# A change to a kernel

A Trainium2 kernel in raw Bass. Each change is traced through the code before it is run; then its result is given, and at the end why.

## The inputs

From the reference program:

~~~python
D_MODEL = 1024
BATCH = 1
SEQ = 256
DEPTH = 2
GRID_W = 64
HEAD_DIM = 64
N_HEADS_TOTAL = D_MODEL // HEAD_DIM
GROUP_HEADS = N_HEADS_TOTAL // 4
GROUP_KV_HEADS = GROUP_HEADS // 2
GQA_GROUP = GROUP_HEADS // GROUP_KV_HEADS
MIX_WIDTH = 4 * GROUP_HEADS * HEAD_DIM
ROPE_THETA = 10000.0
NORM_EPS = 1e-6
Q_BLOCK = 128
NEG_INF = -1e30
NA_WIN_ROWS = 8
NA_WIN_COLS = 16
MLA_Q_RANK = D_MODEL // 4
MLA_KV_RANK = D_MODEL // 8
MLA_NOPE = HEAD_DIM
MLA_ROPE = HEAD_DIM // 2
MLA_V = HEAD_DIM
SW_WINDOW = 128
D_FF = 2816
CONV_W = 3
SPLIT_SIZES = (
    GROUP_HEADS * HEAD_DIM, GROUP_HEADS * HEAD_DIM, GROUP_HEADS * HEAD_DIM,
    MLA_Q_RANK, MLA_KV_RANK, MLA_ROPE,
    GROUP_HEADS * HEAD_DIM, GROUP_KV_HEADS * HEAD_DIM, GROUP_KV_HEADS * HEAD_DIM,
    GROUP_HEADS * HEAD_DIM, GROUP_KV_HEADS * HEAD_DIM, GROUP_KV_HEADS * HEAD_DIM,
)
IN_COLS = sum(SPLIT_SIZES)
HEAD_DIM_2 = D_MODEL // 16
SB_HEADS = 6
ML_HEADS = 6
SG_GROUPS = 4
IN_WIDTH = sum(IN_SIZES)
def setup_inputs(seed=0):
    out = dict(first_inputs(seed))
    for name, value in second_inputs(seed + 1).items():
        if name != "x":
            out[name + "_2"] = value
    return out
def setup_inputs(seed=0):
    import zlib
    import numpy as np
    out = dict(_drawn_inputs(seed))
    spreads = {}
    factors = {'mla_q_gain': 2.866,
     'ax_q_gain': 3.139,
     'ax_k_gain': 3.065,
     'sw_sink': 8.0,
     'conv_b': 4.167,
     'norm1_g_2': 4.338,
     'sb_qn_g_2': 8.0,
     'sb_kn_g_2': 8.0,
     'ml_conv_b_2': 8.0,
     'ml_i_b_2': 64.0,
     'sg_vn_g_2': 8.0,
     'sg_b_2': 8.0,
     'out_g_2': 5.346,
     'norm2_g_2': 8.0}
    for name, (base, spread) in spreads.items():
        noise = np.random.default_rng([zlib.crc32(name.encode()), seed]).standard_normal(out[name].shape)
        drawn = base * np.exp(spread * noise) if base else spread * noise
        out[name] = jnp.asarray(drawn.astype(out[name].dtype))
    for name, factor in factors.items():
        out[name] = (out[name] * factor).astype(out[name].dtype)
    return out
~~~

## The kernel

This version passes the check below. Parts that the changes do not touch are left out, as marked.

~~~python
from contextlib import ExitStack
import numpy as np
import concourse.bass as bass
from concourse import mybir
F32 = mybir.dt.float32
F32R = mybir.dt.float32r
BF16 = mybir.dt.bfloat16
U32 = mybir.dt.uint32
ALU = mybir.AluOpType
ACT = mybir.ActivationFunctionType
AX = mybir.AxisListType.X
P = 128
T = 256
NT = T // P
D = 1024
KD = D // P
L = 2
HD = 64
# ... lines 19 to 35 left out
NSET = 16
PH = 8
TOPK = 16
NKEY = 128
def plan_of(sizes):
    plan, at = {}, 0
    for name, width in sizes:
        plan[name] = (at, width)
        at += width
    return plan, at
CONST, NCONST = plan_of([("ident", P), ("iota", P), ("tril_t", P), ("suffix", P), ("ones", P)])
CONST1, NCONST1 = plan_of([("mask_na", 2 * T), ("mask_sw", 2 * T), ("cos_full", 2 * 32), ("sin_full", 2 * 32),
                           ("cos_mla", 2 * 16), ("sin_mla", 2 * 16), ("cos_row", 2 * 16), ("sin_row", 2 * 16),
                           ("cos_col", 2 * 16), ("sin_col", 2 * 16)])
CONST2, NCONST2 = plan_of([("strict01", 2 * T), ("strict_big", 2 * T), ("causal_big", 2 * T),
                           ("pick", NH6 * P)])
def build(nc, a, out, dbg=None, blocks=(1, 2)):
# ... lines 53 to 68 stand in the diff
        row_loaded = [nc.alloc_semaphore(f"row_loaded{s}") for s in range(SLOTS)]
        semaphores = {}
        numbers_used = set()
        def S(name):
            if name not in semaphores:
                semaphores[name] = nc.alloc_semaphore(name)
                numbers_used.add(semaphores[name].num)
            return semaphores[name]
        def clear_all():
            nums = sorted(numbers_used)
            assert nums == list(range(nums[0], nums[-1] + 1)), nums
            nc.all_engine_barrier(sems_to_clear=range(nums[0], nums[-1] + 1))
        def view(ap, *dims, off=0):
            return bass.AP(ap.tensor, ap.offset + off, [list(ap.ap[0])] + [list(d) for d in dims])
        EXTRA_AT = ARENA_N - max(NCONST1, NCONST2)
        def const(name, *dims, parts=P, off=0):
            for plan, base in ((CONST, None), (CONST1, EXTRA_AT), (CONST2, EXTRA_AT)):
                if name in plan:
                    at, width = plan[name]
                    ap = CON[0:parts, at:at + width] if base is None else ARENA[0:parts, base + at:base + at + width]
# ... lines 89 to 95 stand in the diff
            ap = arena(at, n)
# ... lines 97 to 107 stand in the diff
            mm(out_ap, w_lo, x_hi, start=False, stop=False, skip_group_check=True)
            return mm(out_ap, w_hi, x_lo, start=False, stop=stop, skip_group_check=True)
        with nc.Block() as b:
            @b.sync
            def _(sp):
                sp.dma_start(CON[:, :], a["consts"][:, :]).then_inc(S("set_up_loaded"), 16)
                sp.dma_start(X[:, :, :], a["x"][0].rearrange("(t p) d -> p t d", p=P)
                             ).then_inc(S("set_up_loaded"), 16)
                sp.dma_start(GAINS[:, :, :, :], a["norm_gains"]).then_inc(S("set_up_loaded"), 16)
                sp.wait_ge(S("set_up_loaded"), 48)
            @b.vector
            def _(dve):
                nc.vector.memset(ZERO[:, :], 0.0)
                nc.vector.memset(HALF[:, :], -0.5)
        def pool_rstd(pool, ss, scale, n):
            nc.gpsimd.tensor_scalar(ss, ss, scale, EPS, ALU.mult, ALU.add)
            pool.drain()
            shape = [c for _, c in list(ss.ap)[1:]]
            h = view(HALF[:, 0:n], *([(shape[1], shape[0]), (1, shape[1])] if len(shape) == 2 else [(1, n)]))
            return nc.gpsimd.tensor_tensor(ss, ss, h, ALU.pow)
        def norm_to_ht(tag, l, which, xn_at, junk_at, extra_loads=None, raw=None):
            xn = shaped(xn_at, NT, D)
            junk = shaped(junk_at, NT, D)
            ss = STAT[:, 0:NT]
            def gain(k):
                return GAINS[:, which, l, k:k + 1]
            with nc.Block() as b:
                if extra_loads:
                    @b.sync
                    def _(sp):
                        extra_loads(sp)
                @b.scalar
                def _(act):
                    for t in range(NT):
                        nc.scalar.activation(junk[:, t, :], X[:, t, :], ACT.Square,
                                             accum_out=ss[:, t:t + 1]).then_inc(S(tag + "_squares"), 1)
                    for k in range(KD):
# ... lines 145 to 147 left out
                        nc.scalar.mul(HT_HI[:, k, :], bank[k][:, 0:T], gain(k)).then_inc(S(tag + "_hi"), 1)
                @b.gpsimd
                def _(pool):
                    for t in range(NT):
                        pool.wait_ge(S(tag + "_squares"), t + 1)
                        pool_rstd(pool, ss[:, t:t + 1], 1.0 / D, 1).then_inc(S(tag + "_rstd"), 1)
# ... lines 154 to 166 left out
                def _(pe):
                    turn_all(pe, tag, xn)
        def turn_all(pe, tag, src):
            for t in range(NT):
                pe.wait_ge(S(tag + "_xn"), t + 1)
                for k in range(KD):
                    last = nc.tensor.transpose(bank[k][:, t * P:(t + 1) * P], src[:, t, k * P:(k + 1) * P], ident)
                    if t == NT - 1:
                        last.then_inc(S(tag + "_turned"), 1)
        PIECES, PIECE_N = 8, 2 * 512
        UNITS, UNIT_N = 8, 2 * 512
# ... lines 178 to 182 left out
        def linear(tag, w_view, raw_at, unit_at, chunks, dst_of, preloaded=0, extra_loads=None, extra_dve=None):
# ... lines 184 to 191 left out
            def raw(n):
                q = n // 2
                at = raw_at + (q % PIECES) * PIECE_N + (n % 2) * 512
                return arena(at, chunks[n // KD][2])
            def empty(eng, copy, who, c):
                mine = [m for m, (cc, _) in enumerate(fills) if cc == c and ("act", "dve")[m % 2] == who]
                if mine:
                    eng.wait_ge(S(tag + "_used"), KD * (c + 1))
                for m in mine:
# ... lines 201 to 206 left out
                    copy(to, frm).then_inc(S(f"{tag}_taken_{who}"), 1)
            with nc.Block() as b:
                @b.sync
                def _(sp):
                    if extra_loads:
                        extra_loads(sp)
                    for q in range(preloaded, n_units // 2):
                        if q >= PIECES:
                            sp.wait_ge(S(tag + "_lo"), 2 * (q - PIECES) + 2)
                        linear_load(sp, tag, w_view, raw_at, chunks, q)
                @b.scalar
                def _(act):
                    for n in range(n_units):
# ... lines 220 to 224 left out
                        nc.scalar.copy(unit(n)[0], raw(n)).then_inc(S(tag + "_hi"), 1)
# ... lines 226 to 260 left out
        def add_normed(tag, m, gain, gain_sem, junk, last_x_store=None):
            ss = STAT[:, 0:NT]
            with nc.Block() as b:
                @b.scalar
                def _(act):
                    for t in range(NT):
                        nc.scalar.activation(junk[:, t, :], m[:, t, :], ACT.Square,
                                             accum_out=ss[:, t:t + 1]).then_inc(S(tag + "_squares"), 1)
                @b.gpsimd
                def _(pool):
                    pool.wait_ge(S(tag + "_squares"), NT)
                    pool_rstd(pool, ss, 1.0 / D, NT).then_inc(S(tag + "_rstd"), 1)
# ... lines 273 to 293 left out
        def first_layer(l):
            Z_AT = 0
            RING_AT = Z_AT + NT * IN1
            UNIT_AT = RING_AT + PIECES * PIECE_N
            at = UNIT_AT + UNITS * UNIT_N
            def take(n):
                nonlocal at
                at += n
                assert at <= EXTRA_AT, at
                return at - n
# ... lines 304 to 334 left out
            def early_loads(sp):
                for q in range(PIECES):
                    linear_load(sp, "in1", w_in, RING_AT, in_chunks, q)
                sp.dma_start(ARENA[:, EXTRA_AT:EXTRA_AT + NCONST1], a["consts1"][:, :]).then_inc(S("prep_params"), 16)
# ... lines 339 to 347 left out
                sp.dma_start(arena(bias_at, 4 * NT * T), a["rpb_rows"][l, :, :]).then_inc(S("rpb_loaded"), 16)
# ... lines 349 to 370 left out
            with nc.Block() as b:
                @b.sync
                def _(sp):
                    for q in range(PIECES):
                        linear_load(sp, "out1", w_out, RING_AT, out_chunks, q)
                @b.scalar
                def _(act):
                    junk = shaped(mixed_at + 1600, 256)
                    for t in range(NT):
                        nc.scalar.activation(junk, z[:, t, B_CQ:B_CQ + 256], ACT.Square,
                                             accum_out=ssB[:, t:t + 1])
                        act.drain()
                        nc.scalar.activation(junk[:, 0:128], z[:, t, B_CKV:B_CKV + 128], ACT.Square,
                                             accum_out=ssB[:, 2 + t:3 + t])
# ... lines 385 to 522 left out
            with nc.Block() as b:
                @b.tensor
                def _(pe):
# ... lines 526 to 535 left out
                    def turn(h):
# ... lines 537 to 562 left out
                def _(dve):
                    def scaled(h):
# ... lines 565 to 570 left out
                        sc = scale_of[kind]
                        if kind in ("na", "sw"):
                            add = bias[:, i, :, :] if kind == "na" else const("mask_sw", (T, NT), (1, T))
# ... lines 574 to 612 left out
                def _(pool):
                    for h in range(NHD):
                        pool.wait_ge(S("att_recip"), h + 1)
                        nc.gpsimd.tensor_scalar(p_sb[:, h % 3, 1, :], p_sb[:, h % 3, 1, :], sums[:, h, 1:2], None,
                                                ALU.mult).then_inc(S("att_probs_pool"), 1)
# ... lines 618 to 679 left out
            with nc.Block() as b:
# ... lines 681 to 726 left out
                def _(act):
# ... lines 728 to 749 left out
                    def gelu(s, j):
                        act.wait_ge(S("conv_ready"), j)
                        nc.scalar.activation(ge[s], cc[s][:, 0, :], ACT.Gelu_apprx_tanh).then_inc(S("gelu_ready"), 1)
# ... lines 753 to 828 left out
        def second_layer(l):
            at = 0
            def take(n):
                nonlocal at
                at += n
                assert at <= EXTRA_AT, at
                return at - n
            z = shaped(take(NT * Z2), NT, Z2)
            RING_AT = take(PIECES * PIECE_N)
            UNIT_AT = take(UNITS * UNIT_N)
# ... lines 839 to 891 left out
            with nc.Block() as b:
                @b.sync
                def _(sp):
                    for q in range(PIECES):
                        linear_load(sp, "out2", w_out, RING_AT, out_chunks, q)
# ... lines 897 to 936 left out
                def _(dve):
# ... lines 938 to 977 left out
                    for g in range(6):
                        dve.wait_ge(S("sb_hi"), g + 1)
                        tt(sb_lo[:, g, :], bank[g % 4][:, 0:T], sb_hi[:, g, :], ALU.subtract).then_inc(S("sb_lo"), 1)
# ... lines 981 to 1016 left out
            with nc.Block() as b:
                @b.tensor
                def _(pe):
# ... lines 1020 to 1024 left out
                    def sb_scores(h):
                        if h >= 2:
                            pe.wait_ge(S("sb_scaled"), h - 1)
                        rows = slice((h % 2) * HD, (h % 2 + 1) * HD)
                        scores(bank[h % 2], sb_hi[rows, h // 2, :], sb_lo[rows, h // 2, :],
                               sb_hi[rows, 3 + h // 2, :], sb_lo[rows, 3 + h // 2, :]).then_inc(S("sb_scores"), 1)
                    def ml_scores(h):
# ... lines 1032 to 1038 left out
                        rows = slice((h % 2) * HD, (h % 2 + 1) * HD)
                        scores(bank[h % 2], HT_HI[rows, h // 2, :], HT_LO[rows, h // 2, :],
                               HT_HI[rows, 3 + h // 2, :], HT_LO[rows, 3 + h // 2, :]).then_inc(S("ml_scores"), 1)
# ... lines 1042 to 1082 left out
                def _(dve):
# ... lines 1084 to 1092 left out
                    def softplus(h):
                        dve.wait_ge(S("sb_log"), h + 1)
                        stt(lg[h], zs[h], 0.0, lg[h], ALU.max, ALU.add).then_inc(S("sb_softplus"), 1)
# ... lines 1096 to 1106 left out
                    for h in range(NH6):
# ... lines 1108 to 1117 left out
                        tt(lg[h], two(bank[2 + h % 2]), zs[h], ALU.subtract).then_inc(S("sb_arg"), 1)
# ... lines 1119 to 1157 left out
                def _(act):
# ... lines 1159 to 1174 left out
                    for h in range(NH6):
# ... lines 1176 to 1178 left out
                        nc.scalar.activation(sb_wt[h % 2], lg[h], ACT.Exp, scale=-1.0).then_inc(S("sb_weight"), 1)
# ... lines 1180 to 1183 left out
            with nc.Block() as b:
# ... lines 1185 to 1187 left out
                def _(act):
                    for t in range(NT):
                        nc.scalar.activation(sq16[:, t, :], ycat[:, t, :], ACT.Square).then_inc(S("y_squares"), 1)
                    for k in range(KD):
                        act.wait_ge(S("y_turned"), k + 1)
                        nc.scalar.mul(HT_HI[:, k, :], bank[k][:, 0:T], gain(k)).then_inc(S("y_hi"), 1)
                @b.vector
                def _(dve):
# ... lines 1196 to 1207 left out
                    for k in range(KD):
                        dve.wait_ge(S("y_hi"), k + 1)
                        nc.vector.scalar_tensor_tensor(HT_LO[:, k, :], bank[k][:, 0:T], gain(k), HT_HI[:, k, :],
                                                       ALU.mult, ALU.subtract)
                @b.gpsimd
                def _(pool):
                    for t in range(NT):
                        pool.wait_ge(S("y_sums"), t + 1)
                        pool_rstd(pool, ss16[:, 16 * t:16 * t + 16], 1.0 / HD, 16).then_inc(S("y_rstd"), 1)
                @b.tensor
                def _(pe):
                    turn_all(pe, "y", ycat)
            m = shaped(xn_at, NT, D)
            def add_x(dve):
                dve.wait_ge(S("out2_taken_act"), 2)
                dve.drain()
                nc.vector.tensor_tensor(X[:, :, :], X[:, :, :], m[:, :, :], ALU.add)
            linear("out2", w_out, RING_AT, UNIT_AT, out_chunks,
                   lambda kind, t, n0, w: m[:, t, n0:n0 + w], preloaded=PIECES, extra_dve=add_x)
            peer(l)
            clear_all()
# ... lines 1229 to 1524 stand in the diff
            for semaphore in semaphores.values():
                nc.release_semaphore(semaphore)
            semaphores.clear()
        if 2 in blocks:
            with nc.Fori(0, L) as l:
                second_layer(l)
        with nc.Block() as b:
            @b.sync
            def _(sp):
                sp.dma_start(out[0].rearrange("(t p) d -> p t d", p=P), X[:, :, :]).then_inc(S("stored"), 16)
                sp.wait_ge(S("stored"), 16)
def constants():
    c = [np.zeros((P, n), np.float32) for n in (NCONST, NCONST1, NCONST2)]
    def put(name, value):
        for array, plan in zip(c, (CONST, CONST1, CONST2)):
            if name in plan:
                at, width = plan[name]
# ... lines 1542 to 1552 left out
    before = tok[:, :, None] < keys
# ... lines 1554 to 1570 left out
def lay_out(i):
# ... lines 1572 to 1586 left out
    rows = np.stack([window[:, :, 7 - q:11 - q] for q in range(4)], axis=2)
# ... lines 1588 to 1620 left out
~~~

## The check

Each version is built for the chip and then run in the instruction-level simulator with its race detector on. The run must end, and the outputs must be finite and agree with the reference within bounds. A version can fail by a data race, a semaphore race, a deadlock, NaN or inf, wrong values, a read of memory that it has not written, or a refusal by the build. The simulator fills memory that was never written with NaN and refuses most reads of bytes that still belong to an earlier tile.

## Change 1, to the kernel above

~~~diff
--- before.py
+++ after.py
@@ -53,16 +53,15 @@
     with ExitStack() as ctx:
         sb = lambda name, shape, dt=F32: ctx.enter_context(nc.sbuf_tensor(name, shape, dt))
         X = sb("X", [P, NT, D])
-        HT_HI = sb("HT_HI", [P, KD, T], F32R)
-        HT_LO = sb("HT_LO", [P, KD, T], F32R)
         CON = sb("CON", [P, NCONST])
         ZERO = sb("ZERO", [P, 512], BF16)
         STAT = sb("STAT", [P, 192])
         HALF = sb("HALF", [P, 64])
         GAINS = sb("GAINS", [P, 5, L, KD])
         ARENA_N = 45824
+        HT_AT = ARENA_N
         arena_bytes = -(-nc.sbuf_base // 32) * 32
-        ARENA = sb("ARENA", [P, ARENA_N])
+        ARENA = sb("ARENA", [P, ARENA_N + 2 * KD * T])
         part_tensors = {}
         bank = [ctx.enter_context(nc.psum_tensor(f"bank{i}", [P, 512], F32)) for i in range(8)]
         SLOTS = 12
@@ -89,7 +88,7 @@
                     return view(ap, *dims, off=off) if dims else ap
         ident = const("ident")
         def arena(at, n, parts=P):
-            assert at + n <= ARENA_N, (at, n)
+            assert at + n <= ARENA_N + 2 * KD * T, (at, n)
             return ARENA[0:parts, at:at + n]
         def shaped(at, *shape):
             n = int(np.prod(shape))
@@ -97,11 +96,13 @@
             strides = [int(np.prod(shape[i + 1:])) for i in range(len(shape))]
             return view(ap, *zip(strides, shape))
         def parts(at, n):
-            assert at + n <= ARENA_N, (at, n)
+            assert at + n <= ARENA_N + 2 * KD * T, (at, n)
             if (at, n) not in part_tensors:
                 part_tensors[at, n] = nc.alloc_sbuf_tensor_at(f"PARTS{at}_{n}", [P, n], F32R,
                                                               offset=arena_bytes + 4 * at)
             return part_tensors[at, n][:, :]
+        HT_HI = view(parts(HT_AT, KD * T), (T, KD), (1, T))
+        HT_LO = view(parts(HT_AT + KD * T, KD * T), (T, KD), (1, T))
         def mm3(out_ap, w_hi, w_lo, x_hi, x_lo, start, stop):
             mm = nc.tensor.matmul
             mm(out_ap, w_hi, x_hi, start=start, stop=False, skip_group_check=True)
@@ -1229,296 +1230,292 @@
         def peer(l):
             QUAD = 4
             NPICK = PH * TOPK
-            ROW_AT = 0
-            slot = [arena(ROW_AT + s * 2 * D, 2 * D) for s in range(SLOTS)]
+            units = [(t, h) for t in range(NT) for h in range(PH)]
+            rows = [(t, h * TOPK + k) for t, h in units for k in range(TOPK)]
+            NQ = len(rows) // QUAD
+            PER_UNIT = TOPK // QUAD
+            AHEAD = 2
+            table = a["uv_rows"]
+            slot = [arena(s * 2 * D, 2 * D) for s in range(SLOTS)]
             at = SLOTS * 2 * D
             def take(n):
                 nonlocal at
                 at += n
                 assert at <= ARENA_N, at
                 return at - n
-            HT = shaped(take(KD * T), KD, T)
+            HT = shaped(HT_AT, KD, T)
             q_ring = [shaped(take(2 * T), 2, T) for _ in range(2)]
             wq_at = take(4 * 1024)
             keys_at = take(NSET * NKEY)
             keysT = shaped(keys_at, PH, 2, NKEY)
-            sc = [shaped(take(4 * NKEY), 2, NT, NKEY) for _ in range(2)]
-            rest = shaped(take(4 * NKEY), 2, NT, NKEY)
-            sv = shaped(take(64), 2, NT, TOPK)
-            siu = shaped(take(64), 2, NT, TOPK).bitcast(U32)
-            si = [shaped(take(64), 2, NT, TOPK) for _ in range(2)]
-            best = shaped(take(2 * T), NT, T)
-            rest2 = shaped(take(2 * T), NT, T)
-            bv = shaped(take(32), NT, TOPK)
-            bpu = shaped(take(32), NT, TOPK).bitcast(U32)
-            ku = shaped(take(64), 2, NT, TOPK).bitcast(U32)
-            kf = [shaped(take(64), 2, NT, TOPK) for _ in range(2)]
-            eq = [shaped(take(1024), 2, NT * TOPK, TOPK) for _ in range(2)]
-            idx = shaped(take(2 * NT * (PH + 1) * TOPK), 2, NT, PH + 1, TOPK)
-            gate = shaped(take(T), NT, PH, TOPK)
-            pad = arena(take(16), 1)
+            sc = [shaped(take(4 * NKEY), 2, NT, NKEY) for _ in range(PH)]
+            rest = shaped(take(2 * NKEY), 2, NKEY)
+            sv = shaped(take(2 * TOPK), 2, TOPK)
+            siu = shaped(take(2 * TOPK), 2, TOPK).bitcast(U32)
+            si = shaped(take(2 * TOPK), 2, TOPK)
+            best = arena(take(T), T)
+            rest2 = arena(take(T), T)
+            bv = arena(take(TOPK), TOPK)
+            bpu = arena(take(TOPK), TOPK).bitcast(U32)
+            ku = shaped(take(2 * TOPK), 2, TOPK).bitcast(U32)
+            kf = shaped(take(2 * TOPK), 2, TOPK)
+            eq = shaped(take(2 * TOPK * TOPK), 2, TOPK, TOPK)
+            idx = shaped(take(2 * TOPK), 2, TOPK)
+            number = arena(take(TOPK), TOPK)
+            gate = shaped(take(T), NT, NPICK)
+            gate_sum = arena(take(len(units)), len(units))
             xn_at = take(NT * D)
             xn = shaped(xn_at, NT, D)
-            number = shaped(take(T), NT, NPICK)
             picked = shaped(take(T), NT, NPICK).bitcast(U32)
             dots = shaped(take(T), NT, NPICK)
             gelu_dots = shaped(take(T), NT, NPICK)
             diag = [arena(take(P), P) for _ in range(2 * QUAD)]
             base = arena(take(16), 1)
-            gain_row = arena(ROW_AT, D)
-            junk = shaped(ROW_AT + D, NT, D)
-            def load_wq(sp, c, s):
+            gain_row = arena(0, D)
+            junk = shaped(D, NT, D)
+            ss = STAT[:, 0:NT]
+            def load_wq(sp, c):
+                s = c % 4
                 sp.dma_start(arena(wq_at + s * 1024, 1024), a["wq_tiles"][l, c, :, :]).then_inc(S(f"wq_loaded{s}"), 16)
-            ss = STAT[:, 0:NT]
+            def loads_a_layer(i):
+                return 16 * len(range(i % SLOTS, len(rows), SLOTS))
             with nc.Block() as b:
                 @b.sync
                 def _(sp):
                     sp.dma_start(gain_row, a["norm2_g_2"][bass.ds(l, 1), :].broadcast_to([P, D])
                                  ).then_inc(S("peer_gain_loaded"), 16)
-                    for s in range(4):
-                        load_wq(sp, s, s)
+                    for c in range(4):
+                        load_wq(sp, c)
                     sp.dma_start(arena(keys_at, NSET * NKEY), a["keys_t"][l, :, :]).then_inc(S("keys_loaded"), 16)
                     sp.dma_start(base, a["layer_base"][l, :, :]).then_inc(S("base_loaded"), 16)
-                @b.scalar
-                def _(act):
-                    for t in range(NT):
-                        nc.scalar.activation(junk[:, t, :], X[:, t, :], ACT.Square,
-                                             accum_out=ss[:, t:t + 1]).then_inc(S("peer_squares"), 1)
-                    for k in range(0, KD, 2):
-                        act.wait_ge(S("peer_turned"), k + 1)
-                        nc.scalar.copy(HT[:, k, :], bank[k][:, 0:T])
+                    for c in range(4, NSET):
+                        sp.wait_ge(S("q_filled"), c // 2 - 1)
+                        load_wq(sp, c)
                 @b.gpsimd
                 def _(pool):
                     for t in range(NT):
                         pool.wait_ge(S("peer_squares"), t + 1)
                         pool_rstd(pool, ss[:, t:t + 1], 1.0 / D, 1).then_inc(S("peer_rstd"), 1)
-                @b.vector
-                def _(dve):
-                    dve.wait_ge(S("peer_gain_loaded"), 16)
-                    for t in range(NT):
-                        dve.wait_ge(S("peer_rstd"), t + 1)
-                        nc.vector.scalar_tensor_tensor(xn[:, t, :], X[:, t, :], ss[:, t:t + 1], gain_row,
-                                                       ALU.mult, ALU.mult).then_inc(S("peer_xn"), 1)
-                    for k in range(1, KD, 2):
-                        dve.wait_ge(S("peer_turned"), k + 1)
-                        nc.vector.tensor_copy(HT[:, k, :], bank[k][:, 0:T])
-                @b.tensor
-                def _(pe):
-                    turn_all(pe, "peer", xn)
-            with nc.Block() as b:
-                @b.sync
-                def _(sp):
-                    with sp.Fori(1, PH // 2) as it:
-                        for s in range(4):
-                            sp.wait_ge(S("q_filled"), it * 2 + (s // 2 - 1))
-                            load_wq(sp, it * 4 + s, s)
-                @b.tensor
-                def _(pe):
-                    pe.wait_ge(S("keys_loaded"), 16)
-                    def queries(s, turn, h):
-                        pe.wait_ge(S("q_taken"), h)
-                        for side in range(2):
-                            w = shaped(wq_at + (2 * s + side) * 1024, KD, P)
-                            pe.wait_ge(S(f"wq_loaded{2 * s + side}"), turn)
-                            for k in range(KD):
-                                last = nc.tensor.matmul(bank[s][:, side * T:(side + 1) * T], w[:, k, :], HT[:, k, :],
-                                                        start=(k == 0), stop=(k == KD - 1), skip_group_check=True)
-                        last.then_inc(S("q_filled"), 1)
-                    def score(s, h, h0):
-                        pe.wait_ge(S("q_taken"), h + 2)
-                        pe.wait_ge(S("sc_taken"), h)
-                        for side in range(2):
-                            for t in range(NT):
-                                last = nc.tensor.matmul(bank[2 + s][:, (2 * side + t) * P:(2 * side + t + 1) * P],
-                                                        q_ring[s][:, side, t * P:(t + 1) * P],
-                                                        keysT[:, h0, side, :], start=True, stop=True,
-                                                        skip_group_check=True)
-                        last.then_inc(S("sc_filled"), 1)
-                    queries(0, 16, 1)
-                    with pe.Fori(0, PH // 2 - 1) as it:
-                        queries(1, it * 16 + 16, it * 2 + 2)
-                        score(0, it * 2 + 1, it * 2)
-                        queries(0, it * 16 + 32, it * 2 + 3)
-                        score(1, it * 2 + 2, it * 2 + 1)
-                    queries(1, 8 * PH, PH)
-                    score(0, PH - 1, PH - 2)
-                    score(1, PH, PH - 1)
-                @b.scalar
-                def _(act):
-                    act.sem_inc(S("q_taken"), 2)
-                    act.sem_inc(S("sc_taken"), 2)
-                    def take_queries(s, n):
-                        act.wait_ge(S("q_filled"), n)
-                        nc.scalar.copy(q_ring[s], view(bank[s][:, :], (T, 2), (1, T))).then_inc(S("q_taken"), 1)
-                    def take_scores(s, n):
-                        act.wait_ge(S("sc_filled"), n)
-                        act.wait_ge(S("sc_free"), n)
-                        nc.scalar.copy(view(sc[s], (1, 4 * NKEY)), bank[2 + s][:, :]).then_inc(S("sc_taken"), 1)
-                    take_queries(0, 1)
-                    with act.Fori(0, PH // 2 - 1) as it:
-                        take_queries(1, it * 2 + 2)
-                        take_scores(0, it * 2 + 1)
-                        take_queries(0, it * 2 + 3)
-                        take_scores(1, it * 2 + 2)
-                    take_queries(1, PH)
-                    take_scores(0, PH - 1)
-                    take_scores(1, PH)
-                    act.wait_ge(S("gate_arg"), 1)
-                    nc.scalar.activation(view(gate, (1, NT * P)), view(gate, (1, NT * P)), ACT.Exp
-                                         ).then_inc(S("gate_exp"), 1)
-                @b.vector
-                def _(dve):
-                    v = nc.vector
-                    four = [(side, t) for side in range(2) for t in range(NT)]
-                    dve.sem_inc(S("sc_free"), 2)
-                    def sum_up(s, done, h1):
-                        dve.wait_ge(S("si_free"), done)
-                        for a_ in range(2):
-                            v.reduce_sum(view(idx[:, a_, :, h1, :], ((PH + 1) * TOPK, NT), (1, TOPK)),
-                                         view(eq[s][:, a_, :, :], (256, NT), (16, 16), (1, 16)), AX)
-                    v.memset(view(eq[1], (1, 1024)), 0.0)
-                    with dve.Fori(0, PH // 2) as it:
-                        for s in range(2):
-                            h = it * 2 + s
-                            dve.wait_ge(S("sc_taken"), it * 2 + (s + 3))
-                            v.memset(pad, 0.0)
-                            for a_, t in four:
-                                v.max(sv[:, a_, t, 0:8], sc[s][:, a_, t, :])
-                            dve.drain()
-                            for a_, t in four:
-                                v.max_index(siu[:, a_, t, 0:8], sv[:, a_, t, 0:8], sc[s][:, a_, t, :])
-                                v.match_replace(rest[:, a_, t, :], sv[:, a_, t, 0:8], sc[s][:, a_, t, :], -3e38)
-                            dve.drain()
-                            dve.sem_inc(S("sc_free"), 1)
-                            for a_, t in four:
-                                v.max(sv[:, a_, t, 8:16], rest[:, a_, t, :])
-                            dve.drain()
-                            for a_, t in four:
-                                v.max_index(siu[:, a_, t, 8:16], sv[:, a_, t, 8:16], rest[:, a_, t, :])
-                            for t in range(NT):
-                                v.tensor_tensor(view(best[:, t, 0:1], (16, 16), (1, 16)),
-                                                view(sv[:, 0, t, 0:1], (1, 16), (0, 16)),
-                                                view(sv[:, 1, t, 0:1], (0, 16), (1, 16)), ALU.add)
-                            dve.drain()
-                            dve.wait_ge(S("si_free"), it * 2 + (s + 1))
-                            v.tensor_copy(view(si[s], (1, 64)), view(siu, (1, 64)))
-                            for t in range(NT):
-                                v.max(bv[:, t, 0:8], best[:, t, :])
-                            dve.drain()
-                            for t in range(NT):
-                                v.max_index(bpu[:, t, 0:8], bv[:, t, 0:8], best[:, t, :])
-                                v.match_replace(rest2[:, t, :], bv[:, t, 0:8], best[:, t, :], -3e38)
-                            dve.drain()
-                            for t in range(NT):
-                                v.max(bv[:, t, 8:16], rest2[:, t, :])
-                            dve.drain()
-                            for t in range(NT):
-                                v.max_index(bpu[:, t, 8:16], bv[:, t, 8:16], rest2[:, t, :])
-                            v.tensor_tensor(view(gate[:, :, h, 0:1], (P, NT), (1, 16)), bv,
-                                            view(bv, (TOPK, NT), (0, 16)), ALU.subtract)
-                            dve.drain()
-                            flat = view(bpu, (1, 32))
-                            v.tensor_scalar(view(ku[:, 0, :, :], (1, 32)), flat, 4, None, ALU.logical_shift_right)
-                            v.tensor_scalar(view(ku[:, 1, :, :], (1, 32)), flat, 15, None, ALU.bitwise_and)
-                            dve.drain()
-                            v.tensor_copy(view(kf[s], (1, 64)), view(ku, (1, 64)))
-                            dve.drain()
-                            sum_up(1 - s, it * 2 + (s + 2), h)
-                            for a_ in range(2):
-                                last = v.tensor_tensor(eq[s][:, a_, :, :], view(kf[s][:, a_, :, :], (1, 32), (0, 16)),
-                                                       const("iota", (0, 32), (1, 16)), ALU.is_equal)
-                            last.then_inc(S("eq_ready"), 1)
-                    sum_up(1, PH + 2, PH)
-                    dve.drain()
-                    v.scalar_tensor_tensor(number, view(idx[:, 0, :, 1, 0:1], ((PH + 1) * TOPK, NT), (1, NPICK)),
-                                           float(NKEY), view(idx[:, 1, :, 1, 0:1], ((PH + 1) * TOPK, NT), (1, NPICK)),
-                                           ALU.mult, ALU.add)
-                    dve.wait_ge(S("base_loaded"), 16)
-                    dve.drain()
-                    v.tensor_scalar(picked, number, base, None, ALU.add).then_inc(S("picked_ready"), 1)
-                    dve.sem_inc(S("gate_arg"), 1)
-                    dve.wait_ge(S("gate_exp"), 1)
-                    gs = STAT[:, 0:16]
-                    g16 = view(gate, (16, 16), (1, 16))
-                    v.reduce_sum(gs, g16, AX)
-                    dve.drain()
-                    v.reciprocal(gs, gs)
-                    dve.drain()
-                    v.tensor_tensor(g16, g16, view(gs, (1, 16), (0, 16)), ALU.mult)
-                @b.gpsimd
-                def _(pool):
-                    pool.sem_inc(S("si_free"), 2)
-                    def times_numbers(s, n):
-                        pool.wait_ge(S("eq_ready"), n)
-                        for a_ in range(2):
-                            e = view(eq[s][:, a_, :, :], (256, NT), (16, 16), (1, 16))
-                            last = nc.gpsimd.tensor_tensor(e, e, view(si[s][:, a_, :, :], (TOPK, NT), (0, 16), (1, 16)),
-                                                           ALU.mult)
-                        last.then_inc(S("si_free"), 1)
-                    with pool.Fori(0, PH // 2) as it:
-                        times_numbers(0, it * 2 + 1)
-                        times_numbers(1, it * 2 + 2)
-            rows = [(t, h * TOPK + k) for h in range(PH) for t in range(NT) for k in range(TOPK)]
-            quads = [rows[q:q + QUAD] for q in range(0, len(rows), QUAD)]
-            table = a["uv_rows"]
-            def loads_a_layer(i):
-                return 16 * len(range(i % SLOTS, len(rows), SLOTS))
-            with nc.Block() as b:
-                @b.gpsimd
-                def _(pool):
-                    pool.wait_ge(S("picked_ready"), 1)
                     for i, (t, c) in enumerate(rows):
+                        if i % TOPK == 0:
+                            pool.wait_ge(S("picked_ready"), i // TOPK + 1)
                         if i >= SLOTS:
                             pool.wait_ge(S("row_used"), i - SLOTS + 1)
                         nc.gpsimd.indirect_dma_start(
                             out=slot[i % SLOTS], out_offset=None, in_=table[:, :],
                             in_offset=bass.IndirectOffsetOnAxis(ap=picked[:, t, c:c + 1], axis=0)
                         ).then_inc(row_loaded[i % SLOTS], 16)
+                @b.tensor
+                def _(pe):
+                    turn_all(pe, "peer", xn)
+                    def queries(h):
+                        s = h % 2
+                        if h >= 2:
+                            pe.wait_ge(S("q_taken"), h - 1)
+                        for side in range(2):
+                            w = shaped(wq_at + (2 * s + side) * 1024, KD, P)
+                            pe.wait_ge(S(f"wq_loaded{2 * s + side}"), 16 * (h // 2 + 1))
+                            for k in range(KD):
+                                last = nc.tensor.matmul(bank[4 + s][:, side * T:(side + 1) * T], w[:, k, :],
+                                                        HT[:, k, :], start=(k == 0), stop=(k == KD - 1),
+                                                        skip_group_check=True)
+                        last.then_inc(S("q_filled"), 1)
+                    def score(h):
+                        s = h % 2
+                        pe.wait_ge(S("q_taken"), h + 1)
+                        if h >= 2:
+                            pe.wait_ge(S("sc_taken"), h - 1)
+                        for side in range(2):
+                            for t in range(NT):
+                                last = nc.tensor.matmul(bank[6 + s][:, (2 * side + t) * P:(2 * side + t + 1) * P],
+                                                        q_ring[s][:, side, t * P:(t + 1) * P],
+                                                        keysT[:, h, side, :], start=True, stop=True,
+                                                        skip_group_check=True)
+                        last.then_inc(S("sc_filled"), 1)
+                    def add_rows(q):
+                        for i in range(q * QUAD, (q + 1) * QUAD):
+                            t, c = rows[i]
+                            pe.wait_ge(S("diagonal_ready"), i + 1)
+                            for n in range(2):
+                                last = nc.tensor.matmul(bank[2 * t + n][:, :], diag[i % (2 * QUAD)],
+                                                        slot[i % SLOTS][:, D + n * 512:D + (n + 1) * 512],
+                                                        start=(c == 0), stop=(c == NPICK - 1),
+                                                        skip_group_check=True)
+                            last.then_inc(S("row_used"), 1)
+                    pe.wait_ge(S("peer_ht_act"), KD // 2)
+                    pe.wait_ge(S("peer_ht_dve"), KD // 2)
+                    queries(0)
+                    pe.wait_ge(S("keys_loaded"), 16)
+                    for h in range(1, 4):
+                        queries(h)
+                        score(h - 1)
+                    for h in range(4, PH):
+                        add_rows(h - 4)
+                        queries(h)
+                        score(h - 1)
+                    score(PH - 1)
+                    for q in range(PH - 4, NQ):
+                        add_rows(q)
+                @b.scalar
+                def _(act):
+                    def take_queries(h):
+                        act.wait_ge(S("q_filled"), h + 1)
+                        if h >= 2:
+                            act.wait_ge(S("sc_filled"), h - 1)
+                        nc.scalar.copy(q_ring[h % 2], view(bank[4 + h % 2][:, :], (T, 2), (1, T))
+                                       ).then_inc(S("q_taken"), 1)
+                    def take_scores(h):
+                        act.wait_ge(S("sc_filled"), h + 1)
+                        nc.scalar.copy(view(sc[h], (1, 4 * NKEY)), bank[6 + h % 2][:, :]).then_inc(S("sc_taken"), 1)
+                    def gate_exp(u):
+                        t, h = units[u]
+                        g = gate[:, t, h * TOPK:(h + 1) * TOPK]
+                        act.wait_ge(S("gate_arg"), u + 1)
+                        nc.scalar.activation(g, g, ACT.Exp, accum_out=gate_sum[:, u:u + 1]).then_inc(S("gate_exp"), 1)
+                    def gelu(q):
+                        t, c = rows[q * QUAD]
+                        act.wait_ge(S("dots_ready"), q + 1)
+                        nc.scalar.activation(gelu_dots[:, t, c:c + QUAD], dots[:, t, c:c + QUAD],
+                                             ACT.Gelu_apprx_tanh).then_inc(S("gelu_ready"), 1)
+                    for t in range(NT):
+                        nc.scalar.activation(junk[:, t, :], X[:, t, :], ACT.Square,
+                                             accum_out=ss[:, t:t + 1]).then_inc(S("peer_squares"), 1)
+                    for k in range(0, KD, 2):
+                        act.wait_ge(S("peer_turned"), k + 1)
+                        nc.scalar.copy(HT[:, k, :], bank[k][:, 0:T]).then_inc(S("peer_ht_act"), 1)
+                    take_queries(0)
+                    take_queries(1)
+                    take_scores(0)
+                    take_queries(2)
+                    take_scores(1)
+                    take_queries(3)
+                    take_scores(2)
+                    gate_exp(0)
+                    gate_exp(1)
+                    for q in range(NQ):
+                        gelu(q)
+                        if q + 4 < PH:
+                            take_queries(q + 4)
+                            take_scores(q + 3)
+                        if q + 4 == PH:
+                            take_scores(PH - 1)
+                        u = q // PER_UNIT + AHEAD
+                        if q % PER_UNIT == 2 and u < len(units):
+                            gate_exp(u)
                 @b.vector
                 def _(dve):
+                    v = nc.vector
+                    def first_choice(u):
+                        t, h = units[u]
+                        dve.wait_ge(S("sc_taken"), h + 1)
+                        for side in range(2):
+                            v.max(sv[:, side, 0:8], sc[h][:, side, t, :])
+                        dve.drain()
+                        for side in range(2):
+                            v.max_index(siu[:, side, 0:8], sv[:, side, 0:8], sc[h][:, side, t, :])
+                            v.match_replace(rest[:, side, :], sv[:, side, 0:8], sc[h][:, side, t, :], -3e38)
+                        dve.drain()
+                        for side in range(2):
+                            v.max(sv[:, side, 8:16], rest[:, side, :])
+                        dve.drain()
+                        for side in range(2):
+                            v.max_index(siu[:, side, 8:16], sv[:, side, 8:16], rest[:, side, :])
+                        v.tensor_tensor(view(best, (16, 16), (1, 16)), view(sv[:, 0, 0:1], (1, 16), (0, 16)),
+                                        view(sv[:, 1, 0:1], (0, 16), (1, 16)), ALU.add)
+                        dve.drain()
+                    def second_choice(u):
+                        t, h = units[u]
+                        v.max(bv[:, 0:8], best)
+                        v.tensor_copy(view(si, (1, 2 * TOPK)), view(siu, (1, 2 * TOPK)))
+                        dve.drain()
+                        v.max_index(bpu[:, 0:8], bv[:, 0:8], best)
+                        v.match_replace(rest2, bv[:, 0:8], best, -3e38)
+                        dve.drain()
+                        v.max(bv[:, 8:16], rest2)
+                        dve.drain()
+                        v.max_index(bpu[:, 8:16], bv[:, 8:16], rest2)
+                        v.tensor_scalar(gate[:, t, h * TOPK:(h + 1) * TOPK], bv, bv[:, 0:1], None, ALU.subtract
+                                        ).then_inc(S("gate_arg"), 1)
+                        dve.drain()
+                    def numbers(u):
+                        t, h = units[u]
+                        v.tensor_scalar(ku[:, 0, :], bpu, 4, None, ALU.logical_shift_right)
+                        v.tensor_scalar(ku[:, 1, :], bpu, 15, None, ALU.bitwise_and)
+                        dve.drain()
+                        v.tensor_copy(view(kf, (1, 2 * TOPK)), view(ku, (1, 2 * TOPK)))
+                        dve.drain()
+                        flat = view(eq, (TOPK, 2 * TOPK), (1, TOPK))
+                        v.tensor_tensor(flat, view(kf, (1, 2 * TOPK), (0, TOPK)),
+                                        const("iota", (0, 2 * TOPK), (1, TOPK)), ALU.is_equal)
+                        dve.drain()
+                        v.tensor_tensor(eq, eq, view(si, (TOPK, 2), (0, TOPK), (1, TOPK)), ALU.mult)
+                        dve.drain()
+                        v.reduce_sum(view(idx, (1, 2 * TOPK)), flat, AX)
+                        dve.drain()
+                        v.scalar_tensor_tensor(number, idx[:, 0, :], float(NKEY), idx[:, 1, :], ALU.mult, ALU.add)
+                        dve.wait_ge(S("base_loaded"), 16)
+                        dve.drain()
+                        v.tensor_scalar(picked[:, t, h * TOPK:(h + 1) * TOPK], number, base, None, ALU.add
+                                        ).then_inc(S("picked_ready"), 1)
+                    def normalise(u):
+                        t, h = units[u]
+                        g = gate[:, t, h * TOPK:(h + 1) * TOPK]
+                        dve.wait_ge(S("gate_exp"), u + 1)
+                        v.reciprocal(gate_sum[:, u:u + 1], gate_sum[:, u:u + 1])
+                        dve.drain()
+                        v.tensor_scalar(g, g, gate_sum[:, u:u + 1], None, ALU.mult)
+                        dve.drain()
                     def quad_dots(q):
-                        for j, (t, c) in enumerate(quads[q]):
-                            i = q * QUAD + j
+                        for i in range(q * QUAD, (q + 1) * QUAD):
+                            t, c = rows[i]
                             u = slot[i % SLOTS][:, 0:D]
                             dve.wait_ge(row_loaded[i % SLOTS], l * loads_a_layer(i) + 16 * (i // SLOTS + 1))
-                            last = nc.vector.tensor_tensor_reduce(u, u, xn[:, t, :], 1.0, 0.0, ALU.mult, ALU.add,
-                                                                  dots[:, t, c:c + 1])
+                            last = v.tensor_tensor_reduce(u, u, xn[:, t, :], 1.0, 0.0, ALU.mult, ALU.add,
+                                                          dots[:, t, c:c + 1])
                         last.then_inc(S("dots_ready"), 1)
                     def quad_diagonals(q):
+                        if q % PER_UNIT == 0:
+                            normalise(q // PER_UNIT)
                         dve.wait_ge(S("gelu_ready"), q + 1)
-                        for j, (t, c) in enumerate(quads[q]):
-                            i = q * QUAD + j
+                        for i in range(q * QUAD, (q + 1) * QUAD):
+                            t, c = rows[i]
                             if i >= 2 * QUAD:
                                 dve.wait_ge(S("row_used"), i - 2 * QUAD + 1)
-                            nc.vector.tensor_scalar(diag[i % (2 * QUAD)], ident, gelu_dots[:, t, c:c + 1],
-                                                    view(gate[:, t, 0, 0:1], (1, 1), off=c), ALU.mult, ALU.mult
-                                                    ).then_inc(S("diagonal_ready"), 1)
-                    for q in range(len(quads)):
+                            v.tensor_scalar(diag[i % (2 * QUAD)], ident, gelu_dots[:, t, c:c + 1],
+                                            gate[:, t, c:c + 1], ALU.mult, ALU.mult).then_inc(S("diagonal_ready"), 1)
+                    def add_out(t):
+                        dve.wait_ge(S("row_used"), (t + 1) * NPICK)
+                        for n in range(2):
+                            xx = X[:, t, n * 512:(n + 1) * 512]
+                            v.tensor_tensor(xx, xx, bank[2 * t + n][:, :], ALU.add)
+                    dve.wait_ge(S("peer_gain_loaded"), 16)
+                    for t in range(NT):
+                        dve.wait_ge(S("peer_rstd"), t + 1)
+                        v.scalar_tensor_tensor(xn[:, t, :], X[:, t, :], ss[:, t:t + 1], gain_row,
+                                               ALU.mult, ALU.mult).then_inc(S("peer_xn"), 1)
+                    for k in range(1, KD, 2):
+                        dve.wait_ge(S("peer_turned"), k + 1)
+                        v.tensor_copy(HT[:, k, :], bank[k][:, 0:T]).then_inc(S("peer_ht_dve"), 1)
+                    for u in range(AHEAD):
+                        first_choice(u)
+                        second_choice(u)
+                        numbers(u)
+                    for q in range(NQ):
                         quad_dots(q)
                         if q >= 1:
                             quad_diagonals(q - 1)
-                    quad_diagonals(len(quads) - 1)
-                    dve.wait_ge(S("row_used"), len(rows))
-                    for t in range(NT):
-                        for n in range(2):
-                            xx = X[:, t, n * 512:(n + 1) * 512]
-                            nc.vector.tensor_tensor(xx, xx, bank[2 * t + n][:, :], ALU.add)
-                @b.scalar
-                def _(act):
-                    for q in range(len(quads)):
-                        t, c = quads[q][0]
-                        act.wait_ge(S("dots_ready"), q + 1)
-                        nc.scalar.activation(gelu_dots[:, t, c:c + QUAD], dots[:, t, c:c + QUAD],
-                                             ACT.Gelu_apprx_tanh).then_inc(S("gelu_ready"), 1)
-                @b.tensor
-                def _(pe):
-                    for i, (t, c) in enumerate(rows):
-                        pe.wait_ge(S("diagonal_ready"), i + 1)
-                        for n in range(2):
-                            last = nc.tensor.matmul(bank[2 * t + n][:, :], diag[i % (2 * QUAD)],
-                                                    slot[i % SLOTS][:, D + n * 512:D + (n + 1) * 512],
-                                                    start=(c == 0), stop=(c == NPICK - 1), skip_group_check=True)
-                        last.then_inc(S("row_used"), 1)
+                        u = q // PER_UNIT + AHEAD
+                        if u < len(units):
+                            if q % PER_UNIT == 0:
+                                first_choice(u)
+                            if q % PER_UNIT == 1:
+                                second_choice(u)
+                            if q % PER_UNIT == 2:
+                                numbers(u)
+                        if q == NQ // NT + 1:
+                            add_out(0)
+                    quad_diagonals(NQ - 1)
+                    add_out(NT - 1)
         if 1 in blocks:
             with nc.Fori(0, L) as l:
                 first_layer(l)
~~~

### Trace

1. Hunks, in order.
 - SBUF: `HT_HI` and `HT_LO` stop being tensors. `ARENA` grows by `2 * KD * T` = 4096 words, and `HT_AT = ARENA_N`.
 - `arena` and `parts` get a larger bound, and `HT_HI`/`HT_LO` become F32R views from `parts`.
 - `peer`: new `units`, `rows` order and scratch list; `HT` sits at `HT_AT`; `sc` has 8 buffers; `gate_sum` is new.
 - `peer`: three Blocks become one, on banks 0-3 (sums), 4-5 (queries) and 6-7 (scores).
 - Semaphores: `peer_ht_act` and `peer_ht_dve` are new. `sc_free`, `si_free` and `eq_ready` go. The Pool multiply moves to Vector.

2. Space. Bytes per partition outside the arena: X 8192, CON 2560, ZERO 1024, STAT 768, HALF 256, GAINS 320, total 13120. The arena is 49920 * 4 = 199680, so the sum is 212800. The old sum was 13120 + 16384 + 183296 = 212800, equal, and below about 208 KiB.

3. Does `peer` reach the constants at EXTRA_AT? NCONST2 = 1536 + 768 = 2304 and NCONST1 = 1344, so EXTRA_AT = 43520. The takes: slots 24576, q_ring 25600, wq 29696, keys 31744, sc 35840, rest 36096, sv/siu/si 36192, best/rest2 36704, bv/bpu 36736, ku/kf 36800, eq 37312, idx 37344, number 37360, gate 37616, gate_sum 37632, xn 39680, picked/dots/gelu_dots 40448, diag 41472, base 41488. The end is below 43520.

4. HT views. `parts(HT_AT, 2048)` starts at word 45824, HT_LO at 47872, ending at 49920, exactly the arena's end. Strides (256, 8), (1, 256) give the old [P, 8, 256] shape. Offsets are 4-byte multiples, as the Trainium skill's SBUF page requires for fp32. `HT` in `peer` covers HT_HI's bytes, and the last reader of HT_HI is `out2`, in an earlier Block. Uses of HT_HI in left-out lines cannot be judged.

5. Slot 0 holds `gain_row` (words 0-1023), and `junk` is words 1024-3071. Could a row DMA land on them early? Pool issues row 0 after `picked_ready` 1. That increment follows Vector's `xn` reads of `gain_row` with drains between, and Pool has also waited for both `peer_squares`. Ordered.

6. Query banks. PE waits `peer_ht_act` 4 and `peer_ht_dve` 4 before `queries(0)`, so all eight transpose banks are emptied before banks 4-7 or 0-3 are reused. `queries(2)` reuses bank 4 after `q_taken` 1, which is the copy of query 0; `queries(7)` waits 6, the copy of query 5. `score(2)` waits `sc_taken` 1 and `score(7)` waits 6, each the copy two earlier. `take_queries(h)` overwrites `q_ring[h % 2]` after `sc_filled` h-1, which is score h-2.

7. Weights. c=4 and 5 wait `q_filled` 1, c=6 and 7 wait 2, c=15 waits 6. Slot 3 for c=15 was last used by query 5, whose count is 6. `queries(6)` waits 16*4 = 64 on slots 0 and 1, the fourth load of each. Earlier loads were waited on before the next was issued, so no two DMAs are in flight on one of these semaphores. `keys_loaded` precedes `score(0)`.

8. Deadlock, start. Scalar runs tq0, tq1, ts0, tq2, ts1, tq3, ts2; PE runs q0, q1, s0, q2, s1, q3, s2. Each wait is met by something already issued. gate_exp(0) and (1) need `gate_arg` 1 and 2, which Vector sends needing `sc_taken` 2 and, for the second, `base_loaded` 16. Vector q=0 does dots(0), then first_choice(2), needing `sc_taken` 3 = ts2.

9. Does Scalar q=0 block on tq4 while Vector needs Scalar? tq4 needs `q_filled` 5, after add_rows(0), needing `diagonal_ready` 4. Vector q=1 sends it after dots(1) (rows 4-7, free slots), gate_exp(0) and gelu(0), all earlier. At q=2, tq6 needs add_rows(2), diagonals to 12, from Vector q=3. That needs dots(3), rows 12-15, thus `row_used` 1-4, and gelu(2), issued before tq6. At q=3, tq7 needs diagonals to 16, at Vector q=4: dots(4) needs `row_used` 8, and gelu(3) precedes tq7. At q=4, ts7 needs `score(7)`, which PE issues before add_rows(4) with `q_taken` 8 and `sc_taken` 6 met.

10. Steady state. dots(q) needs `row_used` 4q-8, quads through q-3, while Vector has finished diagonals through q-2. Rows of unit u need `picked_ready` u+1, sent at q = 4(u-2)+2, ahead of q = 4u. gate_exp(u) sits at Scalar q = 4(u-2)+2, after `gate_arg` from Vector q = 4(u-2)+1. The last unit, 15, is numbered at q=54 and first used at q=60. No cycle is found.

11. Slots and diagonals. Row i overwrites its slot after `row_used` i-11, which implies PE has read row i-12. PE needed its diagonal, which followed gelu and so the in-place dot write. `row_loaded` expects `l * loads_a_layer(i) + 16 * (i // SLOTS + 1)`: for l=1, i=0 that is 352+16, matching 22 loads of slot 0. `diag` has 8 buffers and waits `row_used` i-7.

12. Same-engine hazards on Vector. The Vector page warns that a read after write there needs more than program order. first_choice drains between max, max_index/match_replace and max. second_choice drains after the first max, after replacement, after the second max and at its end. numbers drains after ku, kf, the comparison, the multiply, the sum, and before `picked`. normalise drains after the reciprocal and after the product, before diagonals read `gate`. Each single scratch buffer is read by an instruction followed by a drain before the next unit writes it.

13. Values. `best[16i+j] = sv0[i]+sv1[j]`; ku is p>>4 and p&15; `eq[side,k,j] * si[side,j]` summed over j gives the side's key index; number = idx0*128 + idx1. Score columns (2*side+t)*128 match `sc[h][:, side, t, :]`. The exponent's sum comes from `accum_out`, one column per unit, then reciprocal and multiply: the same softmax as before. `bv[:, 0:1]` is the maximum, so arguments are at most 0.

14. PSUM sums. Row order is now t first. c=0 starts and c=127 stops each of banks 0-3, one pair per t. Queries and scores between them start in other banks, and the PSUM page limits `first_mm` to its own bank, so the open sums survive. add_out(0) at q=33 waits `row_used` 128; diagonals(31) were sent at q=32, so this is met. It reads banks 0 and 1 while PE writes 2 and 3. X[:, 0, :] has no later reader in the Block.

15. End of Block. Loads of gain, keys, base, weights and rows have all been waited on before `clear_all`. The semaphore count falls by one, so no exhaustion is added.

16. Weighing. No fault follows from the printed lines. The riskiest access is PE's queries and scores interleaved with row sums while Scalar blocks in `take_queries`; it is closed because gelu(q) always precedes take_queries(q+4), and diagonals(q) need only gelu(q) and dots(q+1). The remaining risk is in left-out uses of HT_HI. The forecast is a pass.

Verdict before the run: it passes the check (chance of passing: 88 in 100).

### Result

The version passed the check. It also gave the right result on a Trainium2 chip.

## Why change 1 passed

A near version failed with a data race:

~~~text
PsumBankConflict: PSUM bank conflict (core 0): Activation READ(bank4) and the earlier PE WRITE(bank4) both use PSUM bank 4, partitions 0-31, and nothing orders them: the earlier instruction is PE instruction #4602 and engine Activation is only synchronized with PE instructions through #4597.
Prior Instruction I-6737 :  PE Matmult wait:S[peer_ht_dve]>=1 out=[dt.float32@bank4_set:[[512, 128], [1, 256]]] in=[dt.float32@ARENA_set+46080:[[49920, 128], [1, 256]], dt.float32@ARENA_set+25728:[[49920, 128], [1, 128]]] start_tensor_calc=False stop_tensor_calc=False tile_size=(128, 128) tile_position=(0, 0) 
[cut]
~~~

From that version to this one:

~~~diff
--- before.py
+++ after.py
@@ -1317,6 +1317,4 @@
                             pe.wait_ge(S(f"wq_loaded{2 * s + side}"), 16 * (h // 2 + 1))
                             for k in range(KD):
-                                if h == 0 and side == 0:
-                                    pe.wait_ge(S("peer_ht_" + ("act", "dve")[k % 2]), k // 2 + 1)
                                 last = nc.tensor.matmul(bank[4 + s][:, side * T:(side + 1) * T], w[:, k, :],
                                                         HT[:, k, :], start=(k == 0), stop=(k == KD - 1),
@@ -1345,4 +1343,6 @@
                                                         skip_group_check=True)
                             last.then_inc(S("row_used"), 1)
+                    pe.wait_ge(S("peer_ht_act"), KD // 2)
+                    pe.wait_ge(S("peer_ht_dve"), KD // 2)
                     queries(0)
                     pe.wait_ge(S("keys_loaded"), 16)
~~~

The place most open to breakage is bank 4. It holds transpose k=4 until Scalar runs `nc.scalar.copy(HT[:, k, :], bank[k][:, 0:T])` for k=4, and `queries(0)` writes `bank[4 + s]` with s=0, the same bank. What closes it is the pair `pe.wait_ge(S("peer_ht_act"), KD // 2)` and `pe.wait_ge(S("peer_ht_dve"), KD // 2)`. Both require 4, so all eight copies have finished before the first query matmul.

The near version waited per k inside `queries`. That covered the operand `HT[:, k, :]` but not the bank being written. The matmul in the message waits `S[peer_ht_dve]>=1`. It reads ARENA+46080 = 45824+256, and weights at 25728 = 25600+128, so it is k=1. By then only act 1 and dve 1 had been waited for. The bank 4 copy is Scalar's third, count 3. The Activation read is therefore likely the k=4 copy; the message does not print that instruction.

The deciding rule is the PSUM page's: two engines may not touch one bank and quadrant together; here, inside one Block, a semaphore wait has to order them. The message applies it. The chip run of the passing version was correct; the near version on a chip is not run.

The trace in hindsight. The forecast was right. Step 6 decided it: both waits at 4 empty all transpose banks before reuse. Step 16 is false in "diagonals(q) need only gelu(q) and dots(q+1)". `quad_diagonals` also waits `row_used` i-7 once i >= 8 (4q-4 for the quad's last row), and each unit's first quad waits `gate_exp` u+1 in `normalise`. Those waits are met: 4q-4 needs quads only through q-2, so no cycle follows. Step 16 also ranked the Scalar interleaving as riskiest, above the bank hand-over that the near version broke. Step 4 left uses of `HT_HI` in left-out lines open; the pass settles that doubt for the checked run.

To carry over. When blocks are merged so that matmuls reuse PSUM banks that other engines are still copying out, check that the wait before the first write covers the last reader of the destination bank, not only the copy that produced the matmul's operand.
